# A change to a kernel

A Trainium2 kernel in Tile. Each change is traced through the code before it is run; then its result is given, and at the end why.

## The inputs

From the reference program:

~~~python
D_MODEL = 1024
BATCH = 1
SEQ = 512
DEPTH = 1
DEC_BATCH = 8
DEC_SEQ = 1
PAST_LEN = 1024
PAGE_SIZE = 128
D_RNN = D_MODEL
N_BLK = 16
BLK_W = D_RNN // N_BLK
CONV_W = 4
RG_C = 8.0
N_HEADS = 16
HEAD_DIM = D_MODEL // N_HEADS
ATTN_W = N_HEADS * HEAD_DIM
Q_BLK = 128
D_FF = ((8 * D_MODEL + 3 * 256 - 1) // (3 * 256)) * 256
N_IN = 2 * D_RNN + 3 * ATTN_W + N_HEADS + 2 * D_MODEL
EPS = 1e-6
kernel_name = "hawk_fox_adaln_decode_step"
~~~

The reference program's inputs, by name, type and shape:

~~~text
x_prompt: float32 [1, 512, 1024]
x_sample: float32 [8, 1, 1024]
c_prompt: float32 [1, 1024]
c_sample: float32 [8, 1024]
cache_k: float32 [1, 80, 128, 16, 64]
cache_v: float32 [1, 80, 128, 16, 64]
cache_logf: float32 [1, 80, 128, 16]
state_conv: float32 [1, 8, 3, 1024]
state_rglru: float32 [1, 8, 1024]
page_table: int32 [8, 8]
ada_w: float32 [1, 1024, 6144]
ada_b: float32 [1, 6144]
norm1_g: float32 [1, 1024]
norm2_g: float32 [1, 1024]
normf_g: float32 [1024]
w_in: float32 [1, 1024, 7184]
b_f: float32 [1, 16]
conv_w: float32 [1, 4, 1024]
conv_b: float32 [1, 1024]
rg_wr: float32 [1, 16, 64, 64]
rg_br: float32 [1, 1024]
rg_wi: float32 [1, 16, 64, 64]
rg_bi: float32 [1, 1024]
rg_lambda: float32 [1, 1024]
w_proj_a: float32 [1, 1024, 1024]
w_proj_b: float32 [1, 1024, 1024]
w_o: float32 [1, 1024, 1024]
w_ffn_in: float32 [1, 1024, 5632]
w_ffn_out: float32 [1, 2816, 1024]
~~~

## The kernel

This version passes the check below.

~~~python
from contextlib import ExitStack, nullcontext
import numpy as np
import concourse.bass as bass
import concourse.tile as tile
from concourse import mybir
from concourse._compat import with_exitstack
F32 = mybir.dt.float32
F32R = mybir.dt.float32r
I32 = mybir.dt.int32
AF = mybir.ActivationFunctionType
ALU = mybir.AluOpType
AX = mybir.AxisListType
PSUM = bass.MemoryType.PSUM
DRAM = bass.MemoryType.DRAM
D = 1024
NP = 512
NS = 8
NT = NP + NS
H = 16
DH = 64
FF = 2816
KT = 8
NPAGE = 8
NPOOL = 80
EPS = 1e-6
HALF = NT // 2
HALVES = ((0, HALF), (HALF, NT))
COL_XR, COL_GR, COL_Q, COL_K, COL_V = 0, 1024, 2048, 3072, 4096
COL_FL, COL_GA, COL_GB = 5120, 5136, 6160
P_N1, P_N2, P_NF, P_CW, P_CB, P_BR, P_BI, P_LAM = 0, 1, 2, 3, 7, 8, 9, 10
P_AB, P_SC, P_H0, P_C = 11, 17, 41, 49
NPAR = 58
C_ID, C_ONE, C_TRI, C_MSK, C_G, C_PVM, C_SEL = 0, 128, 256, 384, 512, 640, 1152
NCONST = 1156
def _consts():
    p = np.arange(128)
    c = np.zeros((128, NCONST), np.float32)
    c[:, C_ID:C_ID + 128] = np.eye(128)
    c[:, C_ONE:C_ONE + 128] = 1.0
    c[:, C_TRI:C_TRI + 128] = p[:, None] > p[None, :]
    c[:, C_MSK:C_MSK + 128] = np.where(p[None, :] > p[:, None], 1e30, 0.0)
    for ft in range(KT):
        for h in range(H):
            c[:, C_G + ft * H + h] = (2 * ft + p // DH) == h
    c[:, C_PVM:C_PVM + 512] = (p[:, None] % 32) == (np.arange(512)[None, :] // DH)
    c[:, C_SEL:C_SEL + 4] = (p[:, None] // 32) == np.arange(4)[None, :]
    e = (np.arange(D)[None, :] // DH) == np.arange(H)[:, None]
    return c, e.astype(np.float32)
@with_exitstack
def kernel_body(ctx, tc, xT, par, gates, b_f, cst, cse, cache_k, cache_v, cache_lf, pt,
                      ada_w, w_in, w_pa, w_pb, w_o, w_fi, w_fo,
                      yT, kT, vT, lfT, convT, rgT):
    nc = tc.nc
    pe, act, dve, pool, sp = nc.tensor, nc.scalar, nc.vector, nc.gpsimd, nc.sync
    keep = ctx.enter_context(tc.tile_pool(name="keep", bufs=1))
    heap = ctx.enter_context(tc.tile_pool(name="heap", bufs=64))
    wp = ctx.enter_context(tc.tile_pool(name="wp", bufs=3))
    pgp = ctx.enter_context(tc.tile_pool(name="pgp", bufs=4))
    sm = ctx.enter_context(tc.tile_pool(name="sm", bufs=4))
    psp = ctx.enter_context(tc.tile_pool(name="psp", bufs=8, space=PSUM))
    drp = ctx.enter_context(tc.tile_pool(name="drp", bufs=1, space=DRAM))
    def slot(name, cols=NT, dt=F32, parts=128):
        return heap.tile([parts, cols], dt, name=name, tag="slot")
    def bank(name, parts=128, cols=512):
        return psp.tile([parts, cols], F32, name=name, tag="bank")
    def small(name, parts, cols, bufs=4):
        return sm.tile([parts, cols], F32, name=name, tag="s_" + name, bufs=bufs)
    cs = keep.tile([128, NCONST], F32, name="cs")
    prm = keep.tile([128, KT, NPAR], F32, name="prm")
    sp.dma_start(prm, par)
    sp.dma_start(cs[:, :C_MSK], cst[:, :C_MSK])
    x = []
    def load_x():
        x.clear()
        for f in range(KT):
            t = slot("x")
            sp.dma_start(t, xT[:, f])
            x.append(t)
    load_x()
    ident = cs[:, C_ID:C_ID + 128]
    ones = cs[:, C_ONE:C_ONE + 128]
    eps = keep.tile([128, 1], F32, name="eps")
    pool.memset(eps, EPS)
    one_col = keep.tile([128, 1], F32, name="one_col")
    pool.memset(one_col, 1.0)
    silc = keep.tile([128, KT, 32], F32, name="silc")
    pool.memset(silc, 0.0)
    act.activation(silc[:, :, 0:9], prm[:, :, P_C:P_C + 9], AF.Silu)
    mod = keep.tile([128, 6, KT, 9], F32, name="mod")
    def cols(src, c0, n=256, k0=0, nk=KT):
        return [(src, k0, nk, c0, n)]
    chunks = [cols(w_in, COL_FL, 128)]
    for i in range(0, KT, 2):
        chunks.append(cols(w_in, COL_Q + 128 * i))
    for i in range(0, KT, 2):
        for c0 in (COL_XR, COL_GR, COL_GA):
            chunks.append(cols(w_in, c0 + 128 * i))
    for i in range(0, KT, 2):
        chunks.append(cols(w_pa, 128 * i))
    for i in range(KT):
        chunks.append(cols(w_in, COL_K + 128 * i, 128) + cols(w_in, COL_V + 128 * i, 128))
    for i in range(0, KT, 2):
        chunks.append(cols(w_in, COL_GB + 128 * i))
    for i in range(0, KT, 2):
        chunks.append(cols(w_pb, 128 * i))
    CH_WO = len(chunks)
    for i in range(0, KT, 2):
        chunks.append(cols(w_o, 128 * i))
    SECT = ((0, 8), (8, 16), (16, 22))
    for j0, j1 in SECT:
        for jt in range(j0, j1):
            chunks.append(cols(w_fi, 128 * jt, 128) + cols(w_fi, FF + 128 * jt, 128))
        for i in range(0, KT, 2):
            chunks.append(cols(w_fo, 128 * i, 256, 128 * j0, j1 - j0))
    units = []
    for c, parts in enumerate(chunks):
        for o in range(0, sum(p[4] for p in parts), 128):
            units.append((c, o, parts[0][2]))
    U_WO = sum(len(range(0, sum(p[4] for p in c), 128)) for c in chunks[:CH_WO])
    U_FI = U_WO + KT
    U_LAST = len(units) - KT
    in_heap = set(range(U_WO + 3, U_WO + KT)) | {U_FI + 3} | set(range(U_LAST + 3, U_LAST + KT))
    raws, splits = {}, {}
    state = {"n": 0, "dma": 0, "split": 0}
    later = {}
    pace = {}
    for n in range(10, 33):
        pace[n] = 2 if n % 2 else 1
    for n in range(33, 41):
        pace[n] = 2
    for n in range(41, 48):
        pace[n] = 2
    def load_chunks(upto):
        while state["dma"] < len(chunks) and state["dma"] <= upto:
            c = state["dma"]
            raw = wp.tile([128, KT, 256], F32, name="wraw", tag="wraw", bufs=2)
            o = 0
            for src, r0, nk, c0, n in chunks[c]:
                sp.dma_start(raw[:, :nk, o:o + n],
                             src[r0:r0 + nk * 128, c0:c0 + n].rearrange("(k p) c -> p k c", p=128))
                o += n
            raws[c] = raw
            state["dma"] += 1
    def split_upto(n):
        while state["split"] < len(units) and state["split"] <= n:
            m = state["split"]
            c, o, nk = units[m]
            load_chunks(c)
            raw = raws[c]
            his, los = [], []
            step = 4 if m in in_heap else KT
            for k0 in range(0, nk, step):
                k1 = min(nk, k0 + step)
                if m in in_heap:
                    hi = slot("whs", 512, F32R).rearrange("p (k c) -> p k c", c=128)
                    lo = slot("wls", 512, F32R).rearrange("p (k c) -> p k c", c=128)
                else:
                    hi = wp.tile([128, KT, 128], F32R, name="whi", tag="whi", bufs=3)
                    lo = wp.tile([128, KT, 128], F32R, name="wlo", tag="wlo", bufs=3)
                src = raw[:, k0:k1, o:o + 128]
                act.copy(hi[:, :k1 - k0], src)
                state["last"] = dve.tensor_tensor(lo[:, :k1 - k0], src, hi[:, :k1 - k0].bitcast(F32), ALU.subtract)
                his += [hi[:, k] for k in range(k1 - k0)]
                los += [lo[:, k] for k in range(k1 - k0)]
            splits[m] = (his, los)
            state["split"] += 1
    def defer(k, fn):
        later.setdefault(state["n"] + k, []).append(fn)
    def begin():
        n = state["n"]
        state["n"] += 1
        load_chunks(units[min(n + 4, len(units) - 1)][0])
        split_upto(n + 2)
        if n in pace:
            some_scores(pace[n])
        return n
    def half_product(n, j, a, out):
        hi, lo = splits[n]
        nk = units[n][2]
        t0, t1 = HALVES[j]
        for k in range(nk):
            ah, al = a[k]
            for m, (wt, at) in enumerate(((hi, ah), (lo, ah), (hi, al))):
                pe.matmul(out[:, :HALF], lhsT=wt[k], rhs=at[:, t0:t1],
                          start=k == 0 and m == 0, stop=k == nk - 1 and m == 2)
    def run_later(n):
        for fn in later.pop(n, []):
            fn()
    def product(name, a, evac, mid=None):
        n = begin()
        for j in range(2):
            b = bank(f"{name}_{j}")
            half_product(n, j, a, b)
            evac(j, b[:, :HALF])
            if j == 0 and mid is not None:
                mid()
        run_later(n)
    def to(t, fn):
        def evac(j, b):
            t0, t1 = HALVES[j]
            fn(t[:, t0:t1], b)
        return evac
    def split(name, raw, scale=None):
        hi = slot(name + "h", dt=F32R)
        lo = slot(name + "l", dt=F32R)
        if scale is None:
            act.copy(hi, raw)
            dve.tensor_tensor(lo, raw, hi.bitcast(F32), ALU.subtract)
        else:
            act.activation(hi, raw, AF.Copy, scale=scale)
            dve.scalar_tensor_tensor(lo, raw, scale, hi.bitcast(F32), ALU.mult, ALU.subtract)
        return hi, lo
    ada_acc = {}
    def ada_piece(which, kq):
        if kq == 0:
            ada_acc[which] = bank(f"ada{which}")
        acc = ada_acc[which]
        for g2 in range(2):
            raw = pgp.tile([128, 2, 512], F32, name="araw", tag="pg")
            c0 = which * 2048 + g2 * 1024
            sp.dma_start(raw, ada_w[kq * 128:kq * 128 + 128, c0:c0 + 1024].rearrange("p (g c) -> p g c", g=2))
            for gg in range(2):
                g = 2 * g2 + gg
                pe.matmul(acc[32 * g:32 * g + 32, :], lhsT=silc[:, kq], rhs=raw[:, gg],
                          start=kq == 0, stop=kq == KT - 1, tile_position=(0, 32 * g))
    def ada_copy(which):
        sb = slot("adas", 512)
        act.copy(sb, ada_acc[which])
        ada_acc[which] = sb
    def ada_end(which):
        sb = ada_acc.pop(which)
        tp = bank(f"adat{which}")
        for b in range(4):
            pe.transpose(tp[:, b * 128:b * 128 + 128], sb[:, b * 128:b * 128 + 128], ident)
        tv = tp.rearrange("p (b g c) -> p b g c", b=4, g=4)
        for i in range(2):
            for hf in range(2):
                dve.tensor_tensor(
                    mod[:, which * 2 + i, 4 * hf:4 * hf + 4, :], tv[:, :, 2 * i + hf, 0:9],
                    prm[:, 4 * hf:4 * hf + 4, P_AB + which * 2 + i:P_AB + which * 2 + i + 1].to_broadcast([128, 4, 9]),
                    ALU.add)
    def sum_squares(name, f, acc, src, j):
        t0, t1 = HALVES[j]
        if f == 0:
            act.activation(acc[:, t0:t1], src[:, t0:t1], AF.Square)
        else:
            q_ = heap.tile([128, HALF], F32, name=name, tag="slot")
            act.activation(q_, src[:, t0:t1], AF.Square)
            dve.tensor_tensor(acc[:, t0:t1], acc[:, t0:t1], q_, ALU.add)
    def rstd_half(name, ssum, r, j):
        t0, t1 = HALVES[j]
        ps = bank(f"{name}_{j}")
        pe.matmul(ps[:, :HALF], lhsT=ones, rhs=ssum[:, t0:t1], start=True, stop=True)
        act.activation(r[:, t0:t1], ps[:, :HALF], AF.Sqrt, bias=eps, scale=1.0 / D)
        dve.reciprocal(r[:, t0:t1], r[:, t0:t1])
    def amplitude(name, scl, g):
        amp = keep.tile([128, KT, 9], F32, name=name + "amp")
        dve.scalar_tensor_tensor(amp, mod[:, scl], 1.0, prm[:, :, g:g + 1].to_broadcast([128, KT, 9]),
                                 ALU.add, ALU.mult)
        return amp
    def modulate(t, f, amp, shf, j):
        e_ = HALF if j == 0 else NP
        t0 = 0 if j == 0 else HALF
        if j == 1:
            pool.tensor_tensor(t[:, NP:], t[:, NP:], amp[:, f, 1:9], ALU.mult)
            pool.tensor_tensor(t[:, NP:], t[:, NP:], mod[:, shf, f, 1:9], ALU.add)
        dve.tensor_scalar(t[:, t0:e_], t[:, t0:e_], amp[:, f, 0:1], mod[:, shf, f, 0:1], ALU.mult, ALU.add)
    ptb = keep.tile([1, NS * NPAGE], I32, name="ptb")
    sp.dma_start(ptb, pt.rearrange("a b -> (a b)")[None, :])
    idx = keep.tile([NS * NPAGE, 1], I32, name="idx")
    sp.dma_start(idx, pt.rearrange("a (b c) -> (a b) c", c=1))
    lfp = []
    def past_load():
        t = wp.tile([NS * NPAGE, 2048], F32, name="lfp", tag="wraw", bufs=2)
        pool.indirect_dma_start(out=t, out_offset=None, in_=cache_lf,
                                in_offset=bass.IndirectOffsetOnAxis(ap=idx[:, 0:1], axis=0),
                                bounds_check=NPOOL - 1)
        lfp.append(t.rearrange("p (k h) -> p h k", h=H))
    lks = []
    suf = []
    def past_turn(b):
        tp = bank(f"lft{b}")
        for n in range(8):
            pe.transpose(tp[:, 64 * n:64 * n + 64], lfp[0][:, 8 * b + n], ident[:64, :64])
        lk = slot("lk", 512)
        act.copy(lk, tp)
        after = slot("after", 512)
        lkv = lk.rearrange("p (a j) -> p j a", j=NPAGE)
        lav = after.rearrange("p (a j) -> p j a", j=NPAGE)
        pool.memset(lav[:, 7], 0.0)
        pool.tensor_copy(lav[:, 6], lkv[:, 7])
        for j in range(5, -1, -1):
            pool.tensor_tensor(lav[:, j], lav[:, j + 1], lkv[:, j + 1], ALU.add)
        lks.append((lk, after))
    def past_sums(b):
        lk, after = lks[b]
        sf = bank(f"suf{b}")
        pe.matmul(sf, lhsT=cs[:, C_TRI:C_TRI + 128], rhs=lk, start=True, stop=False)
        pe.matmul(sf, lhsT=ones, rhs=after, start=False, stop=True)
        t = slot("suf", 512)
        act.copy(t, sf)
        suf.append(t)
    ss1 = slot("ss1")
    r1 = slot("r1")
    for f in range(KT):
        for j in range(2):
            sum_squares("sq1", f, ss1, x[f], j)
    for j in range(2):
        rstd_half("r1", ss1, r1, j)
    xn = []
    for f in range(KT):
        t = slot("xn")
        dve.tensor_tensor(t, x[f], r1, ALU.mult)
        xn.append(t)
    for k in range(KT):
        ada_piece(0, k)
    load_chunks(1)
    ada_copy(0)
    ada_end(0)
    amp1 = amplitude("n1", 1, P_N1)
    h = []
    for f in range(KT):
        t = xn[f]
        for j in range(2):
            modulate(t, f, amp1, 0, j)
        h.append(split("h", t))
        if f == 0:
            split_upto(0)
    split_upto(1)
    sp.dma_start(cs[:, C_MSK:], cst[:, C_MSK:])
    def log1p(name, e, n, out):
        z, z2, t = (small(name + s, 128, n, 1) for s in "abc")
        dve.tensor_scalar(t, e, 2.0, None, ALU.add)
        dve.reciprocal(t, t)
        dve.tensor_tensor(z, e, t, ALU.mult)
        dve.tensor_tensor(z2, z, z, ALU.mult)
        dve.tensor_scalar(t, z2, 2.0 / 17.0, 2.0 / 15.0, ALU.mult, ALU.add)
        for k in (13, 11, 9, 7, 5, 3, 1):
            dve.tensor_tensor(t, t, z2, ALU.mult)
            dve.tensor_scalar(t, t, 2.0 / k, None, ALU.add)
        dve.tensor_tensor(out, t, z, ALU.mult)
    qtd = drp.tile([NS, D], F32, name="qtd")
    fld = drp.tile([H, NT], F32, name="fld")
    lfd = drp.tile([H, NT], F32, name="lfd")
    ftd = drp.tile([H, NP], F32, name="ftd")
    mtd = drp.tile([128, 2], F32, name="mtd")
    bf = keep.tile([H, 1], F32, name="bf")
    sp.dma_start(bf, b_f)
    lf = keep.tile([H, NT], F32, name="lf")
    LC = H * NT // 128
    flat = lambda a: a.rearrange("h t -> (h t)").rearrange("(p c) -> p c", p=128)
    def forget_logits():
        fl = slot("fl", parts=H)
        product("pfl", h, to(fl, lambda t, b: act.activation(t, b[:H], AF.Identity, bias=bf)))
        sp.dma_start(fld, fl)
    def log_forget():
        a = small("fa", 128, LC, 1)
        e = small("fe", 128, LC, 1)
        l1 = small("fl1", 128, LC, 1)
        sp.dma_start(a, flat(fld))
        act.activation(e, a, AF.Abs)
        act.activation(e, e, AF.Exp, scale=-1.0)
        log1p("fz", e, LC, l1)
        dve.scalar_tensor_tensor(a, a, 0.0, l1, ALU.min, ALU.subtract)
        sp.dma_start(flat(lfT), a)
        sp.dma_start(flat(lfd), a)
        sp.dma_start(lf, lfd)
        fcs = slot("fcs", NP, parts=H)
        fone = slot("fone", NP, parts=H)
        pool.memset(fone, 1.0)
        dve.tensor_tensor_scan(fcs, fone, lf[:, :NP], 0.0, ALU.mult, ALU.add)
        sp.dma_start(ftd, fcs)
    cl = keep.tile([128, KT], F32, name="cl")
    cneg = keep.tile([128, KT], F32, name="cneg")
    def decay():
        le = small("le", 128, KT, 1)
        ll = small("ll", 128, KT, 1)
        act.activation(le, prm[:, :, P_LAM], AF.Abs)
        act.activation(le, le, AF.Exp, scale=-1.0)
        log1p("lz", le, KT, ll)
        dve.tensor_scalar(le, prm[:, :, P_LAM], -1.0, 0.0, ALU.mult, ALU.max)
        dve.tensor_tensor(le, le, ll, ALU.add)
        dve.tensor_scalar(cl, le, -8.0, None, ALU.mult)
        dve.tensor_scalar(cneg, le, 8.0, None, ALU.mult)
    S = []
    loads = []
    def page_load(cache, s, j):
        pg = pgp.tile([128, D], F32, name="pg", tag="pg")
        n = s * NPAGE + j
        with tc.issue_after(loads[-4].ins) if len(loads) >= 4 else nullcontext():
            r = sp.value_load(ptb[0:1, n:n + 1], min_val=0, max_val=NPOOL - 1)
        loads.append(sp.dma_start(pg, cache[bass.ds(r, 1)].rearrange("a p c -> (a p) c")))
        return pg
    qb = {}
    pend = []
    def sample_scores(s, j):
        if s == 0 and j == 0:
            S.extend(slot("S", 512) for _ in range(2))
        if j == 0:
            t = pgp.tile([128, D], F32, name="qb", tag="qb", bufs=1)
            sp.dma_start(t, qtd[s:s + 1, :].partition_broadcast(128))
            qb[0] = t
        pg = page_load(cache_k, s, j)
        pool.tensor_tensor(pg, pg, qb[0], ALU.mult)
        pend.append((s, j, pg))
    def score_sums(n=0):
        while len(pend) > n:
            s, j, pg = pend.pop(0)
            with tc.issue_after(state["last"].ins):
                dve.tensor_reduce(S[j // 4][:, (j % 4) * 128 + s * H:(j % 4) * 128 + s * H + H],
                                  pg.rearrange("p (h d) -> p h d", d=DH), AX.X, ALU.add)
    scores_todo = [(s, j) for s in range(NS) for j in range(NPAGE)]
    def some_scores(n):
        score_sums()
        for _ in range(n):
            if scores_todo:
                sample_scores(*scores_todo.pop(0))
    q = []
    def q_tile(i):
        t = slot("q")
        product(f"q{i}", h, to(t, act.copy))
        q.append(t)
    def q_samples():
        for b in range(2):
            tp = bank(f"qt{b}", NS)
            for f in range(4):
                pe.transpose(tp[:, 128 * f:128 * f + 128], q[4 * b + f][:, NP:], ident)
            t = slot("qt", 512, parts=NS)
            act.activation(t, tp, AF.Copy, scale=DH ** -0.5)
            sp.dma_start(qtd[:, 512 * b:512 * b + 512], t)
    forget_logits()
    decay()
    for i in range(KT):
        q_tile(i)
        ada_piece(1, i)
        if i == 1:
            past_load()
        if 2 <= i < 4:
            past_turn(i - 2)
        if 4 <= i < 6:
            past_sums(i - 4)
    ada_copy(1)
    conv_out = keep.tile([128, KT, 27], F32, name="conv_out")
    rg_out = keep.tile([128, KT, 9], F32, name="rg_out")
    g = [None] * KT
    lru = {}
    def conv(i):
        gr = slot("gw", 256)
        sp.dma_start(gr, gates[i])
        xr, xc = slot("xr"), slot("xc")
        def evac(j, b):
            t0, t1 = HALVES[j]
            act.copy(xr[:, t0:t1], b)
            act.activation(xc[:, t0:t1], b, AF.Identity, scale=cw[3], bias=prm[:, i, P_CB:P_CB + 1])
        cw = [prm[:, i, P_CW + n:P_CW + n + 1] for n in range(4)]
        sc = prm[:, i, P_SC:P_SC + 24].rearrange("p (s n) -> p n s", n=3)
        co = conv_out[:, i, 3:27].rearrange("p (s n) -> p n s", n=3)
        product(f"xr{i}", h, evac)
        gw = slot("gws", 512, F32R)
        act.copy(gw[:, :256], gr)
        dve.tensor_tensor(gw[:, 256:], gr, gw[:, :256].bitcast(F32), ALU.subtract)
        for n in range(3):
            d = 3 - n
            dve.scalar_tensor_tensor(xc[:, d:NP], xr[:, :NP - d], cw[n], xc[:, d:NP], ALU.mult, ALU.add)
        for n in range(3):
            dve.scalar_tensor_tensor(xc[:, NP:], sc[:, n], cw[n], xc[:, NP:], ALU.mult, ALU.add)
        pool.tensor_copy(conv_out[:, i, 0:3], xr[:, NP - 3:NP])
        pool.tensor_copy(co[:, 0:2], sc[:, 1:3])
        pool.tensor_copy(co[:, 2], xr[:, NP:])
        lru[i] = {"xc": xc, "xs": split("xc", xc), "gw": gw}
    def lru_gates(i):
        L = lru[i]
        xh, xl = L.pop("xs")
        gw = L.pop("gw")
        L["gate"] = []
        for n in range(2):
            c = 128 * n
            gt = slot("gate")
            for j, (t0, t1) in enumerate(HALVES):
                b = bank(f"gate{i}_{n}_{j}")
                for m, (o_, at) in enumerate(((0, xh), (256, xh), (0, xl))):
                    pe.matmul(b[:, :HALF], lhsT=gw[:, o_ + c:o_ + c + 128], rhs=at[:, t0:t1], start=m == 0, stop=m == 2)
                act.activation(gt[:, t0:t1], b[:, :HALF], AF.Sigmoid, bias=prm[:, i, P_BR + n:P_BR + n + 1])
            L["gate"].append(gt)
        dve.tensor_tensor(L["xc"], L["xc"], L["gate"][1], ALU.mult)
    def lru_exp(i):
        L = lru[i]
        r = L["gate"][0]
        a, th = slot("a"), slot("th")
        act.activation(a, r, AF.Exp, scale=cl[:, i:i + 1])
        act.activation(th, r, AF.Tanh, scale=cneg[:, i:i + 1])
        act.activation(r, a, AF.Square)
        dve.scalar_tensor_tensor(th, r, 1.0, th, ALU.add, ALU.mult)
        L["a"], L["th"] = a, th
    def lru_scan(i):
        L = lru[i]
        act.activation(L["th"], L["th"], AF.Sqrt)
        u, a, hh = L["th"], L["a"], L["gate"][1]
        act.copy(u[:, 0:1], one_col)
        dve.tensor_tensor(u, u, L["xc"], ALU.mult)
        dve.tensor_tensor_scan(hh[:, :NP], a[:, :NP], u[:, :NP], 0.0, ALU.mult, ALU.add)
        dve.tensor_tensor(hh[:, NP:], a[:, NP:], prm[:, i, P_H0:P_H0 + NS], ALU.mult)
        dve.tensor_tensor(hh[:, NP:], hh[:, NP:], u[:, NP:], ALU.add)
        act.copy(rg_out[:, i], hh[:, NP - 1:])
        dve.tensor_tensor(hh, hh, L["ge"], ALU.mult)
    def lru_g(i):
        g[i] = split("g", lru.pop(i)["gate"][1])
    def gelu(i):
        ge = slot("ge")
        lru[i]["ge"] = ge
        product(f"gr{i}", h, to(ge, lambda t, b: act.activation(t, b, AF.Gelu_apprx_tanh)))
    def both(fn, i):
        fn(i)
        fn(i + 1)
    tA = [None] * KT
    def gate_a(i):
        t = slot("tA")
        product(f"ga{i}", h, to(t, lambda t, b: act.activation(t, b, AF.Sigmoid)))
        tA[i] = t
    def branch_a(i):
        product(f"pa{i}", g, to(tA[i], lambda t, b: dve.tensor_tensor(t, b, t, ALU.mult)))
    for i in range(0, KT, 2):
        conv(i)
        if i == 0:
            ada_end(1)
            q_samples()
        conv(i + 1)
        if i == 0:
            log_forget()
        gelu(i)
        lru_gates(i)
        gelu(i + 1)
        lru_gates(i + 1)
        both(lru_exp, i)
        gate_a(i)
        both(lru_scan, i)
        gate_a(i + 1)
        both(lru_g, i)
    sp.dma_start(convT, conv_out)
    sp.dma_start(rgT, rg_out)
    for i in range(KT):
        branch_a(i)
    g = None
    st = keep.tile([128, 2], F32, name="st")
    mb = keep.tile([H, 2, NS], F32, name="mb")
    mx = small("mxs", 128, 2, 1)
    nm = small("nm", 128, 1, 1)
    lt, pw = [], []
    def past_logits():
        for b in range(2):
            for jh in range(2):
                sv = S[jh].rearrange("p (j s h) -> p j s h", j=4, s=NS)[:, :, :, 8 * b:8 * b + 8]
                fv = suf[b].rearrange("p (h s j) -> p j s h", h=8, s=NS)
                for j in range(4):
                    eng = pool if j % 2 else dve
                    eng.tensor_tensor(sv[:, j], sv[:, j], fv[:, 4 * jh + j], ALU.add)
    def past_max():
        for b in range(2):
            tp = bank(f"lgt{b}")
            for n in range(4):
                pe.transpose(tp[:, 128 * n:128 * n + 128], S[b][:, 128 * n:128 * n + 128], ident)
            dve.tensor_reduce(mx[:, b:b + 1], tp, AX.X, ALU.max)
            lt.append(tp)
        dve.tensor_tensor(st[:, 0:1], mx[:, 0:1], mx[:, 1:2], ALU.max)
        dve.tensor_scalar(nm, st[:, 0:1], -1.0, None, ALU.mult)
        for b in range(2):
            pl = slot("plg", 512)
            act.activation(pl, lt[b], AF.Exp, bias=nm, accum_out=mx[:, b:b + 1])
            lt[b] = pl
        dve.tensor_tensor(st[:, 1:2], mx[:, 0:1], mx[:, 1:2], ALU.add)
        sp.dma_start(mtd, st)
        sp.dma_start(mb, mtd.rearrange("(s h) c -> h c s", h=H))
    def past_weights():
        for b in range(2):
            tp = bank(f"pwt{b}")
            for n in range(4):
                pe.transpose(tp[:, 128 * n:128 * n + 128], lt[b][:, 128 * n:128 * n + 128], ident)
            t = slot("pw", 512)
            act.copy(t, tp)
            pw.append(t)
        lt.clear()
    zer = keep.tile([128, 128], F32, name="zer")
    pool.memset(zer, 0.0)
    pvm = cs[:, C_PVM:C_PVM + 512]
    pvt = keep.tile([128, KT * NS], F32, name="pvt")
    pv = {}
    def sample_values(r, j):
        if j == 0:
            pv[0] = bank(f"pv{r}")
            pe.matmul(pv[0], lhsT=zer, rhs=pvm, start=True, stop=False)
        pgs = [page_load(cache_v, 2 * r + a, j) for a in range(2)]
        for gq in range(4):
            s, hf = 2 * r + gq // 2, gq % 2
            c = (j % 4) * 128 + s * H + hf * 8
            pe.matmul(pv[0][32 * gq:32 * gq + 8, :], lhsT=pw[j // 4][:, c:c + 8],
                      rhs=pgs[gq // 2][:, 512 * hf:512 * hf + 512], start=False, stop=j == NPAGE - 1,
                      tile_position=(0, 32 * gq))
        if j == NPAGE - 1:
            dr = slot("dr", 512)
            dve.tensor_tensor(dr, pv[0], pvm, ALU.mult)
            pv["todo"] = r, dr
        elif "todo" in pv:
            r0, dr = pv.pop("todo")
            fold_values(r0, dr)
    def fold_values(r, dr):
        ps = bank(f"pvs{r}")
        for c in range(4):
            pe.matmul(ps[:, 4 * c:4 * c + 4], lhsT=dr[:, 128 * c:128 * c + 128],
                      rhs=cs[:, C_SEL:C_SEL + 4], start=True, stop=True)
        act.copy(pvt.rearrange("p (h c s) -> p c s h", h=2, c=4)[:, :, 2 * r:2 * r + 2],
                 ps[:, :16].rearrange("p (c s h) -> p c s h", c=4, s=2))
    values_todo = [(r, j) for r in range(4) for j in range(NPAGE)]
    def some_values(n):
        for _ in range(n):
            if values_todo:
                sample_values(*values_todo.pop(0))
    qk8 = keep.tile([128, KT * NS], F32, name="qk8")
    v8 = keep.tile([128, KT * NS], F32, name="v8")
    msk = cs[:, C_MSK:C_MSK + 128]
    o = [None] * KT
    kvs = [dict() for _ in range(KT)]
    def k_product(i, mid=None):
        t, kh, kl = slot("kt"), slot("kh", dt=F32R), slot("kl", dt=F32R)
        def evac(j, b):
            t0, t1 = HALVES[j]
            act.copy(kh[:, t0:t1], b)
            act.copy(t[:, t0:t1], b)
            dve.tensor_tensor(kl[:, t0:t1], b, kh[:, t0:t1].bitcast(F32), ALU.subtract)
        if i == 0:
            q_split(0)
        product(f"k{i}", h, evac, mid)
        kvs[i]["k"] = kh, kl
        pool.tensor_tensor(qk8[:, NS * i:NS * i + NS], t[:, NP:], q[i][:, NP:], ALU.mult)
        q[i] = None
        sp.dma_start(kT[128 * i:128 * i + 128, :], t)
    def q_split(i):
        kvs[i]["q"] = split("qs", q[i], -(DH ** -0.5))
    def v_product(i, mid=None):
        t = slot("vt")
        product(f"v{i}", h, to(t, act.copy), mid)
        kvs[i]["vt"] = t
        pool.tensor_copy(v8[:, NS * i:NS * i + NS], t[:, NP:])
        sp.dma_start(vT[128 * i:128 * i + 128, :], t)
        if i + 1 < KT:
            q_split(i + 1)
    def v_tokens(i):
        vt = kvs[i].pop("vt")
        tp = bank(f"vt{i}")
        for n in range(4):
            pe.transpose(tp[:, 128 * n:128 * n + 128], vt[:, 128 * n:128 * n + 128], ident)
        vh = slot("vh", 512, F32R)
        vl = slot("vl", 512, F32R)
        act.copy(vh, tp)
        dve.tensor_tensor(vl, tp, vh.bitcast(F32), ALU.subtract)
        kvs[i]["v"] = vh, vl
    fbs, prob, pts = {}, {}, {}
    def decay_rows(hd):
        fb = slot("fb", 512)
        sp.dma_start(fb, ftd[hd:hd + 1, :].partition_broadcast(128))
        fm = slot("fm", 512)
        pool.tensor_tensor(fm.rearrange("p (b c) -> p b c", b=4), fb.rearrange("p (b c) -> p b c", b=4),
                           msk.unsqueeze(1).to_broadcast([128, 4, 128]), ALU.add)
        fbs[hd] = fb, fm
    def scores(hd):
        i, a = divmod(hd, 2)
        (kh, kl), (qh, ql) = kvs[i]["k"], kvs[i]["q"]
        pr = slice(64 * a, 64 * a + 64)
        fb, fm = fbs.pop(hd)
        prob[hd] = []
        for b in range(4):
            n = 128 * b
            sc = bank(f"sc{hd}_{b}")
            for m, (qq, kk) in enumerate(((qh, kh), (ql, kh), (qh, kl))):
                pe.matmul(sc[:, :n + 128], lhsT=qq[pr, n:n + 128], rhs=kk[pr, :n + 128], start=m == 0, stop=m == 2)
            p = slot("p", 512)
            mu = small("mu", 128, 4, 8)
            if b:
                dve.tensor_tensor_reduce(p[:, :n], fb[:, :n], sc[:, :n], 1.0, 3.0e38, ALU.add, ALU.min, mu[:, 0:1])
            dve.tensor_tensor_reduce(p[:, n:n + 128], fm[:, n:n + 128], sc[:, n:n + 128], 1.0,
                                     mu[:, 0:1] if b else 3.0e38, ALU.add, ALU.min, mu[:, 1:2])
            act.activation(p[:, :n + 128], p[:, :n + 128], AF.Exp, bias=mu[:, 1:2], scale=-1.0, accum_out=mu[:, 2:3])
            prob[hd].append((p, mu))
        for b in range(4):
            n = 128 * b + 128
            p, mu = prob[hd][b]
            dve.reciprocal(mu[:, 3:4], mu[:, 2:3])
            act.activation(p[:, :n], p[:, :n], AF.Copy, scale=mu[:, 3:4])
    def turn(hd):
        ps_ = prob.pop(hd)
        pts[hd] = []
        for kb in range(4):
            n = 128 * (4 - kb)
            tp = bank(f"ptt{hd}_{kb}")
            for b in range(kb, 4):
                pe.transpose(tp[:, 128 * (b - kb):128 * (b - kb) + 128], ps_[b][0][:, 128 * kb:128 * kb + 128], ident)
            ph = slot("ph", 512, F32R)
            pl = slot("pl", 512, F32R)
            act.copy(ph[:, :n], tp[:, :n])
            dve.tensor_tensor(pl[:, :n], tp[:, :n], ph[:, :n].bitcast(F32), ALU.subtract)
            pts[hd].append((ph, pl, n))
    def values(hd):
        i, a = divmod(hd, 2)
        pr = slice(64 * a, 64 * a + 64)
        vh, vl = kvs[i]["v"]
        if a == 0:
            o[i] = slot("oh", dt=F32R), slot("ol", dt=F32R)
        oh, ol = o[i]
        po = bank(f"po{hd}")
        for kb, (ph, pl, n) in enumerate(pts.pop(hd)):
            for m, (vv, pp) in enumerate(((vh, ph), (vl, ph), (vh, pl))):
                pe.matmul(po[:, 128 * kb:], lhsT=vv[:, 128 * kb:128 * kb + 128], rhs=pp[:, :n],
                          start=kb == 0 and m == 0, stop=kb == 3 and m == 2)
        act.copy(oh[pr, :NP], po[pr])
        dve.tensor_tensor(ol[pr, :NP], po[pr], oh[pr, :NP].bitcast(F32), ALU.subtract)
        if a == 1:
            kvs[i] = None
    ex = keep.tile([H, 2, NS], F32, name="ex")
    em = [slot("em", 512, parts=H) for _ in range(2)]
    def join_weights():
        for b in range(2):
            sp.dma_start(em[b], cse[:, 512 * b:512 * b + 512])
        sn = bank("sn", H, NS)
        for f in range(KT):
            pe.matmul(sn, lhsT=cs[:, C_G + H * f:C_G + H * f + H], rhs=qk8[:, NS * f:NS * f + NS],
                      start=f == 0, stop=f == KT - 1)
        mp = small("mp", H, NS, 1)
        mm = small("mm", H, NS, 1)
        sx = small("sx", H, NS, 1)
        dve.tensor_scalar(sx, sn, DH ** -0.5, None, ALU.mult)
        dve.tensor_tensor(mp, mb[:, 0], lf[:, NP:], ALU.add)
        dve.tensor_tensor(mm, mp, sx, ALU.max)
        dve.tensor_tensor(mp, mp, mm, ALU.subtract)
        dve.tensor_tensor(sx, sx, mm, ALU.subtract)
        act.activation(ex[:, 0], mp, AF.Exp)
        act.activation(ex[:, 1], sx, AF.Exp)
        dve.tensor_tensor(mm, mb[:, 1], ex[:, 0], ALU.mult)
        dve.tensor_tensor(mm, mm, ex[:, 1], ALU.add)
        dve.reciprocal(mm, mm)
        dve.tensor_tensor(ex, ex, mm.unsqueeze(1).to_broadcast([H, 2, NS]), ALU.mult)
    def join_values():
        xp = bank("xp")
        for f in range(KT):
            pe.matmul(xp[:, 16 * f:16 * f + 16], lhsT=em[f // 4][:, (f % 4) * 128:(f % 4) * 128 + 128],
                      rhs=ex.rearrange("h c s -> h (c s)"), start=True, stop=True)
        xv = xp[:, :128].rearrange("p (f c s) -> p f c s", f=KT, c=2)
        o8 = small("o8", 128, KT * NS, 1)
        o8v, pvv, v8v = (t.rearrange("p (f s) -> p f s", f=KT) for t in (o8, pvt, v8))
        dve.tensor_tensor(o8v, pvv, xv[:, :, 0], ALU.mult)
        dve.tensor_tensor(v8v, v8v, xv[:, :, 1], ALU.mult)
        dve.tensor_tensor(o8, o8, v8, ALU.add)
        for f in range(KT):
            act.copy(o[f][0][:, NP:], o8v[:, f])
            dve.tensor_tensor(o[f][1][:, NP:], o8v[:, f], o[f][0][:, NP:].bitcast(F32), ALU.subtract)
    sB = [None] * KT
    def gate_b(i, mid=None):
        t = slot("sB")
        product(f"gb{i}", h, to(t, lambda t, b: act.activation(t, b, AF.Sigmoid)), mid)
        sB[i] = t
    decay_rows(0)
    k_product(0)
    v_product(0)
    scores(0)
    decay_rows(1)
    PV0 = 8
    for hd in range(2 * KT):
        i, a = divmod(hd, 2)
        if hd + 1 < 2 * KT:
            scores(hd + 1)
        if hd + 2 < 2 * KT:
            decay_rows(hd + 2)
        def mid():
            if a == 0:
                v_tokens(i)
            turn(hd)
            if hd == PV0 - 1:
                past_weights()
            elif hd >= PV0:
                some_values(1)
        if hd == PV0 - 2:
            some_scores(64)
            score_sums()
            past_logits()
        if i + 1 < KT:
            (v_product if a else k_product)(i + 1, mid)
        else:
            gate_b(a, mid)
        values(hd)
        if hd == PV0 - 2:
            past_max()
        if hd >= PV0:
            some_values(1)
    for i in range(2, KT):
        gate_b(i, lambda: some_values(2 if i < 5 else 1))
        some_values(2 if i < 5 else 1)
        if i == 5:
            some_values(32)
            join_weights()
    fold_values(*pv.pop("todo"))
    join_values()
    mix = [None] * KT
    def merge(i):
        t = sB[i]
        product(f"pb{i}", o, to(t, lambda t, b: dve.tensor_tensor(t, b, t, ALU.mult)))
        dve.tensor_tensor(t, t, tA[i], ALU.add)
        mix[i] = split("mix", t)
        sB[i] = tA[i] = None
    for i in range(KT):
        if i == 6:
            ada_copy(2)
        elif i == 7:
            ada_end(2)
            load_x()
        merge(i)
        if i < 4:
            ada_piece(2, 2 * i)
            ada_piece(2, 2 * i + 1)
    amp2 = amplitude("n2", 4, P_N2)
    def residual(f, ps, gate, j):
        if j == 0:
            dve.scalar_tensor_tensor(x[f][:, :HALF], ps[:, :HALF], mod[:, gate, f, 0:1], x[f][:, :HALF],
                                     ALU.mult, ALU.add)
            return
        n = NP - HALF
        dve.scalar_tensor_tensor(x[f][:, HALF:NP], ps[:, :n], mod[:, gate, f, 0:1], x[f][:, HALF:NP],
                                 ALU.mult, ALU.add)
        t = small("rs", 128, NS)
        dve.tensor_tensor(t, ps[:, n:HALF], mod[:, gate, f, 1:9], ALU.mult)
        dve.tensor_tensor(x[f][:, NP:], x[f][:, NP:], t, ALU.add)
    ss2, r2 = slot("ss2"), slot("r2")
    h2 = [(slot("h2h", dt=F32R), slot("h2l", dt=F32R)) for _ in range(KT)]
    def h2_half(j):
        t0, t1 = HALVES[j]
        for f in range(KT):
            t = slot("h2r")
            eng = pool if f % 2 else dve
            eng.tensor_tensor(t[:, t0:t1], x[f][:, t0:t1], r2[:, t0:t1], ALU.mult)
            modulate(t, f, amp2, 3, j)
            act.copy(h2[f][0][:, t0:t1], t[:, t0:t1])
            dve.tensor_tensor(h2[f][1][:, t0:t1], t[:, t0:t1], h2[f][0][:, t0:t1].bitcast(F32), ALU.subtract)
    def by_halves(name, a, done, between):
        ns = []
        for j in range(2):
            for i in range(KT):
                if j == 0:
                    ns.append(begin())
                b = bank(f"{name}{i}_{j}")
                half_product(ns[i], j, a, b)
                done(i, j, b)
                if j == 1 and i == 0:
                    between(0)
    def wo_done(i, j, b):
        residual(i, b, 2, j)
        sum_squares("sq2", i, ss2, x[i], j)
    def wo_between(j):
        rstd_half("r2", ss2, r2, j)
        h2_half(j)
    by_halves("wo", mix, wo_done, wo_between)
    def swish(b, t, j):
        t0, t1 = HALVES[j]
        act.activation(t[:, t0:t1], b[:, :HALF], AF.Silu)
    def times_up(b, t, j):
        t0, t1 = HALVES[j]
        dve.tensor_tensor(t[:, t0:t1], b[:, :HALF], t[:, t0:t1], ALU.mult)
    ss3, r3 = slot("ss3"), slot("r3")
    def fo_done(i, j, b):
        residual(i, b, 5, j)
        sum_squares("sq3", i, ss3, x[i], j)
    def fo_between(j):
        rstd_half("r3", ss3, r3, j)
        t0, t1 = HALVES[j]
        for f in range(KT):
            y = heap.tile([128, HALF], F32, name="y", tag="slot")
            dve.scalar_tensor_tensor(y, x[f][:, t0:t1], prm[:, f, P_NF:P_NF + 1], r3[:, t0:t1], ALU.mult, ALU.mult)
            sp.dma_start(yT[128 * f:128 * f + 128, t0:t1], y)
    for j0, j1 in SECT:
        ac = []
        first = 2 if j0 == 0 else 0
        if first:
            ts = [slot("sw"), slot("sw")]
            ns = [begin() for _ in range(4)]
            for j in range(2):
                for m in range(4):
                    b = bank(f"fi{m}_{j}")
                    half_product(ns[m], j, h2, b)
                    (times_up if m % 2 else swish)(b, ts[m // 2], j)
                    if j == 0 and m == 0:
                        wo_between(1)
            ac = [split("ac", t) for t in ts]
        for jt in range(j0 + first, j1):
            t = slot("sw")
            product(f"gu{jt}", h2, lambda j, b: swish(b, t, j))
            product(f"up{jt}", h2, lambda j, b: times_up(b, t, j))
            ac.append(split("ac", t))
        if j1 == FF // 128:
            by_halves("fo", ac, fo_done, fo_between)
            fo_between(1)
        else:
            for i in range(KT):
                product(f"fo{j0}_{i}", ac, lambda j, b: residual(i, b, 5, j))
_OUTS = [("yT", (D, NT)), ("kT", (D, NT)), ("vT", (D, NT)), ("lfT", (H, NT)),
         ("convT", (128, KT, 27)), ("rgT", (128, KT, 9))]
def _layout(inp):
    f = lambda n: np.asarray(inp[n])
    x = np.concatenate([f("x_prompt")[0], f("x_sample")[:, 0]], 0)
    rows = [f("norm1_g"), f("norm2_g"), f("normf_g")[None], f("conv_w")[0], f("conv_b"), f("rg_br"), f("rg_bi"),
            f("rg_lambda"), f("ada_b").reshape(6, D), f("state_conv").reshape(24, D), f("state_rglru")[0],
            f("c_prompt"), f("c_sample")]
    par = np.concatenate(rows, 0)
    gates = np.zeros((KT, 128, 2, 2, DH), np.float32)
    for n, w in enumerate((f("rg_wr")[0], f("rg_wi")[0])):
        for b in range(H):
            a = b % 2
            gates[b // 2, DH * a:DH * a + DH, n, a] = w[b]
    cst, cse = _consts()
    return {
        "xT": x.T.reshape(KT, 128, NT).transpose(1, 0, 2),
        "par": par.T.reshape(KT, 128, NPAR).transpose(1, 0, 2),
        "gates": gates.reshape(KT, 128, 256),
        "b_f": f("b_f").reshape(H, 1),
        "cst": cst, "cse": cse,
        "cache_k": f("cache_k").reshape(NPOOL, 128, D),
        "cache_v": f("cache_v").reshape(NPOOL, 128, D),
        "cache_lf": f("cache_logf").reshape(NPOOL, 128 * H),
        "pt": f("page_table"),
        "ada_w": f("ada_w")[0], "w_in": f("w_in")[0], "w_pa": f("w_proj_a")[0], "w_pb": f("w_proj_b")[0],
        "w_o": f("w_o")[0], "w_fi": f("w_ffn_in")[0], "w_fo": f("w_ffn_out")[0],
    }
def kernel(**inputs):
    import concourse.bacc as _bacc
    from concourse.bass_utils import run_bass_kernel_spmd as _run
    nc = _bacc.Bacc("TRN2", target_bir_lowering=False, num_devices=1)
    arrays, args = {}, []
    for name, a in _layout(inputs).items():
        a = np.ascontiguousarray(a)
        arrays[f"in_{name}_dram"] = a
        args.append(nc.dram_tensor(f"in_{name}_dram", a.shape, mybir.dt.from_np(a.dtype), kind="ExternalInput").ap())
    for name, shape in _OUTS:
        args.append(nc.dram_tensor(f"out_{name}_dram", shape, F32, kind="ExternalOutput").ap())
    with tile.TileContext(nc) as tc:
        kernel_body(tc, *args)
    r = _run(nc, [arrays], core_ids=[0]).results[0]
    yT, kT, vT, lfT, convT, rgT = (np.asarray(r[f"out_{n}_dram"]) for n, _ in _OUTS)
    c = np.ascontiguousarray
    conv = convT.transpose(2, 1, 0).reshape(27, D)
    rg = rgT.transpose(2, 1, 0).reshape(9, D)
    return (
        c(yT[:, :NP].T).reshape(1, NP, D), c(yT[:, NP:].T).reshape(NS, 1, D),
        c(kT[:, :NP].T).reshape(1, 1, NP, H, DH), c(vT[:, :NP].T).reshape(1, 1, NP, H, DH),
        c(lfT[:, :NP].T).reshape(1, 1, NP, H),
        c(conv[:3]).reshape(1, 1, 3, D), c(rg[:1]).reshape(1, 1, D),
        c(kT[:, NP:].T).reshape(1, NS, 1, H, DH), c(vT[:, NP:].T).reshape(1, NS, 1, H, DH),
        c(lfT[:, NP:].T).reshape(1, NS, 1, H),
        c(conv[3:]).reshape(1, NS, 3, D), c(rg[1:]).reshape(1, NS, D),
    )
~~~

## The check

Each version is built for the chip and then run in the instruction-level simulator with its race detector on. The run must end, and the outputs must be finite and agree with the reference within bounds. A version can fail by a data race, a semaphore race, a deadlock, NaN or inf, wrong values, a read of memory that it has not written, or a refusal by the build. The simulator fills memory that was never written with NaN and refuses most reads of bytes that still belong to an earlier tile. Tile gives a tile its slot at its first write; tiles of one tag take their slots in the order in which the code first writes them, while other ready work may be reordered; a deadlock over slots is found when the kernel is built.

## Change 1, to the kernel above

~~~diff
--- before.py
+++ after.py
@@ -937,7 +937,8 @@
     for name, shape in _OUTS:
         args.append(nc.dram_tensor(f"out_{name}_dram", shape, F32, kind="ExternalOutput").ap())
     with tile.TileContext(nc) as tc:
-        kernel_body(tc, *args)
+        with tc.manual_schedule(engines={nc.scalar.engine}):
+            kernel_body(tc, *args)
     r = _run(nc, [arrays], core_ids=[0]).results[0]
     yT, kT, vT, lfT, convT, rgT = (np.asarray(r[f"out_{n}_dram"]) for n, _ in _OUTS)
     c = np.ascontiguousarray
~~~

### Trace

1. The diff has one hunk. In `kernel`, `kernel_body(tc, *args)` now runs inside `with tc.manual_schedule(engines={nc.scalar.engine})`. No buffer, bank, tag, shape or index changes. What changes is the order on one queue, ScalarE, for the whole body. The implementation of `manual_schedule` is not printed. By its name and argument, it keeps ScalarE instructions in the order of the code, while the other engines are still scheduled freely.

2. Operands and memory: no instruction is added, so nothing new can be illegal or unwritten, and no space grows. Semaphores are still generated from dependencies. The question is whether code order on ScalarE is compatible with the slot waits. That order fails wherever a ScalarE first write waits for a release that needs a later ScalarE instruction.

3. An ordinary trip, `product` at n=1. `begin` calls `split_upto(n + 2)`, so `act.copy(hi...)` writes the `whi` of unit 3. The tag has `bufs=3`, so this waits for unit 0, whose matmuls belong to the preceding `product`. Unit 0's evacuation by `act.activation(t, b[:H], ...)` also lies earlier in ScalarE order. Nothing later is needed, and steady `product` calls close at that.

4. The place where weights live longest is `by_halves("wo", ...)`. The units before it count 1 (forget) + 8 (q) + 24 (xr, gr, ga) + 8 (pa) + 16 (k, v) + 8 (gb) + 8 (pb) = 73, so U_WO = 73 and U_FI = 81. `in_heap` contains 76 to 80 and 84. Units 73, 74 and 75 therefore hold all three `whi` and all three `wlo` slots, and units 81 and 82 need that tag again.

5. Trips for j=0. At i=0, n=73 and the split reaches 75. At i=5, n=78 and it reaches 80, all in the heap. At i=6, n=79 and `split_upto(81)` emits `act.copy` into a `whi`. That waits for a release of 73, 74 or 75. Each is read again in the j=1 pass by `half_product(ns[i], j, a, b)`, so the earliest release is after wo0_1.

6. Does the wait for 81 already lock? TensorE needs units 79 and 80 for wo6_0 and wo7_0, split earlier at i=4 and i=5. Their banks come free through `residual`, which at j=0 is VectorE work on `ps`, `mod` and `x`, with no ScalarE input still pending. wo0_1 can therefore run, unit 73 is released, and the copy for 81 goes ahead. This one closes.

7. At i=7, n=80 and `begin()` runs `split_upto(82)`. Its `act.copy` for unit 82 needs a second slot of the three, so unit 74 or 75 must finish its j=1 matmuls, wo1_1 or wo2_1. Only after that `begin()` does the code reach `done(7, 0, b)`, whose `sum_squares("sq2", 7, ss2, x[7], 0)` issues the `AF.Square` on ScalarE. In code order, copy(82) precedes Square(7, j=0).

8. Can wo1_1 run without that Square? After wo0_1 the code does `if j == 1 and i == 0: between(0)`, and `wo_between(0)` calls `rstd_half("r2", ss2, r2, 0)`. That takes `bank("r2_0")` and writes it with `pe.matmul(..., rhs=ssum[:, t0:t1], ...)`. Banks share the tag `bank`, and tiles of one tag are first written in code order, so r2_0 is written before wo1_1 and wo2_1. Free banks do not lift that order. The r2_0 matmul reads the finished first half of `ss2`, including the VectorE add of Square(7)'s `q_`.

9. The circle: copy(82) waits for release of 74 or 75; those wait for wo1_1 or wo2_1; those wait behind the first write of r2_0; r2_0 waits for Square(7, j=0); Square(7) stands behind copy(82) on ScalarE. The Trainium skill says that the ScalarE queue is strict FIFO, so nothing at run time passes the blocked copy. With free scheduling, Square(7) depends on the residual of wo7_0, not on copy(82), and can go ahead of copy(82), which removes the last link.

10. Remaining places: `product` during attention, `past_max` and `h2_half` may hold further tight orders, but the circle above depends on no timing. Data races and wrong values are not suggested, since dependencies are still tracked.

11. Weighing: the circle is certain if ScalarE is kept in code order, and it comes from slot allocation, so it should be found when the kernel is built. The remaining doubt is the unprinted meaning of `manual_schedule`. The forecast is a deadlock over the `whi` slots at the start of the second half of the `wo` pass.

Verdict before the run: it deadlocks (chance of passing: 8 in 100).

### Result

The version deadlocked.

~~~text
DeadlockException: Deadlock detected!
Tile wraw_9544 (needed by I-9545, InstDMACopy from kernel.py::139) is waiting for a slot of tag 'wraw' (without tag= or offset=, a tile's tag is its name) of pool 'wp' (bufs=2); all of that tag's slots are held by wraw_9096, wraw_9173.
Tile whi_9209 (needed by I-9211, InstTensorCopy from kernel.py::161) is waiting for a slot of tag 'whi' (without tag= or offset=, a tile's tag is its name) of pool 'wp' (bufs=3); all of that tag's slots are held by whi_8869, whi_8952, whi_9176.
If the tiles on a line above must be live at the same time, raise bufs= for their tag or give some of them another tag.
  line 939, in kernel: with tile.TileContext(nc) as tc:
~~~

## Trying a fix

Steps 7 to 9 found it. Counting tiles and instructions from the code, `whi_9209` is unit 82; `whi_8952` and `whi_9176` are units 75 and 81, leaving `whi_8869` as unit 74. `wraw_9544`, the chunk for unit 85, is downstream: `wraw_9096` holds unit 82's raw weights.

~~~diff
--- before.py
+++ after.py
@@ -843,8 +843,10 @@
             for i in range(KT):
                 if j == 0:
-                    ns.append(begin())
+                    ns.append(state["n"])
                 b = bank(f"{name}{i}_{j}")
                 half_product(ns[i], j, a, b)
                 done(i, j, b)
+                if j == 0:
+                    begin()
                 if j == 1 and i == 0:
                     between(0)
@@ -878,5 +880,6 @@
         if first:
             ts = [slot("sw"), slot("sw")]
-            ns = [begin() for _ in range(4)]
+            ns = [begin(), begin()]
+            ns += [state["n"], state["n"] + 1]
             for j in range(2):
                 for m in range(4):
@@ -886,4 +889,6 @@
                     if j == 0 and m == 0:
                         wo_between(1)
+            begin()
+            begin()
             ac = [split("ac", t) for t in ts]
         for jt in range(j0 + first, j1):
~~~

The copy for 82 now follows Square(7, j=0), so `r2_0` and wo1_1 can run. The same slip stood in the four early `begin()` calls: the copy for 85 needs unit 81 released by fi0_1, which needs `h2_half(1)` later on ScalarE. Two calls move behind that loop; units 83 and 84 are still split beforehand. No space grows. A further tight order in the heap is the remaining risk. Chance of passing: 87 in 100.

The patched version passed the check.

The run confirms that the two reorderings together remove the deadlock with ScalarE still pinned to code order; the patched version was not run on a chip. The patch cures the fault and undoes no line of the change. It gives up lookahead: each split in the first half of `by_halves` comes after that trip's `done`, and units 85 and 86 wait for the loop. Neither reordering was tested alone.

## Why change 1 failed

The rule is that, on an engine held to code order, an instruction that must wait for a slot may not stand ahead of work on which that slot's release depends. Here the slots come from tag `whi`, and `by_halves` reads its weights twice with `between(0)` in the middle. Before the change, free scheduling protected these lines: the Square could pass the blocked copy.

On a chip. The build stops while the instructions are being ordered, so no program exists and nothing reaches a chip.

The trace in hindsight. The forecast was right, and by the true cause: steps 7 to 9 decided it.

Step 4 is incomplete in "`in_heap` contains 76 to 80 and 84": with 149 units, U_LAST = 141 and 144 to 148 belong too. The circle does not use them.

Step 1 rested on a guess about `manual_schedule`, which is not printed; the message and the passing patched version fit it. The message also bears out step 6: unit 81 got its slot.

Step 10 left the rest open. By the code, `ns = [begin() for _ in range(4)]` holds a second circle: the copy for unit 85 precedes the Sqrt of `wo_between(1)`. No run showed it alone; the patched version moves that copy behind the loop.

To carry over. When an engine is pinned to code order, look for each instruction of that engine that must wait for a slot, such as a prefetch copy, and check whether that slot's release depends on work that stands later on the same engine.
